# Spatial-gating work moved into the u projection, with a delayed gate and a later low half

A Trainium2 kernel in Tile, reviewed for correctness before it was run.

## The reference

~~~python
import math
import jax, jax.numpy as jnp
from jax import lax
import numpy as np
D_MODEL = 2048
BATCH = 1
SEQ = 256
DEPTH = 1
DEC_BATCH = 1
DEC_SEQ = 64
PAST_LEN = 512
CHUNK = 64
ATTN_WIDTH = 1024
SGU_WIDTH = 1024
HEAD_DIM = 64
N_HEADS = ATTN_WIDTH // HEAD_DIM
N_KV_HEADS = 2
GQA_GROUP = N_HEADS // N_KV_HEADS
WINDOW = 128
N_BAND = WINDOW // CHUNK
N_BUCKETS = 32
MAX_DISTANCE = 128
SGU_CHUNK = 128
SGU_GROUPS = 8
SGU_GROUP_CH = SGU_WIDTH // SGU_GROUPS
D_FF = 4 * D_MODEL
KV_WIDTH = N_KV_HEADS * HEAD_DIM
IN_WIDTH = ATTN_WIDTH + 2 * KV_WIDTH + 2 * SGU_WIDTH
EPS = 1e-6
NEG_INF = -1e30
kernel_name = 'hymba_swa_sink_gmlp_stream_step'
def rmsnorm(x, g):
    xf = x.astype(jnp.float32)
    y = xf * lax.rsqrt(jnp.mean(xf * xf, axis=-1, keepdims=True) + EPS)
    return (y * g.astype(jnp.float32)).astype(x.dtype)
def t5_bucket(n):
    half = N_BUCKETS // 2
    max_exact = half // 2
    offset = jnp.where(n < 0, half, 0)
    a = jnp.abs(n)
    af = jnp.maximum(a, 1).astype(jnp.float32)
    large = max_exact + (jnp.log(af / max_exact) / math.log(MAX_DISTANCE / max_exact)
                         * (half - max_exact)).astype(jnp.int32)
    large = jnp.minimum(large, half - 1)
    return offset + jnp.where(a < max_exact, a, large)
def rel_bias(table, q_pos, k_pos):
    n = q_pos[:, None] - k_pos[None, :]
    b = table[t5_bucket(n)].astype(jnp.float32)
    return jnp.transpose(b, (2, 0, 1)).reshape(N_KV_HEADS, GQA_GROUP, q_pos.shape[0], k_pos.shape[0])
def sink_attention(q, k, v, bias, sinks, valid=None):
    s = jnp.einsum('...qhgd,...khd->...hgqk', q, k).astype(jnp.float32) * (HEAD_DIM ** -0.5) + bias
    if valid is not None:
        s = jnp.where(valid, s, NEG_INF)
    sink = sinks.astype(jnp.float32)[..., None]
    m = jnp.maximum(jnp.max(s, axis=-1), sink)
    p = jnp.exp(s - m[..., None])
    w = p / (jnp.sum(p, axis=-1, keepdims=True) + jnp.exp(sink - m)[..., None])
    return jnp.einsum('...hgqk,...khd->...qhgd', w.astype(v.dtype), v)
def project(x, ln_g, w_in, q_g, k_g):
    lead = x.shape[:-1]
    z = rmsnorm(x, ln_g) @ w_in
    q = z[..., :ATTN_WIDTH].reshape(*lead, N_KV_HEADS, GQA_GROUP, HEAD_DIM)
    k = z[..., ATTN_WIDTH:ATTN_WIDTH + KV_WIDTH].reshape(*lead, N_KV_HEADS, HEAD_DIM)
    v = z[..., ATTN_WIDTH + KV_WIDTH:ATTN_WIDTH + 2 * KV_WIDTH].reshape(*lead, N_KV_HEADS, HEAD_DIM)
    zs = z[..., ATTN_WIDTH + 2 * KV_WIDTH:]
    return rmsnorm(q, q_g), rmsnorm(k, k_g), v, zs
def attn_prompt(q, k, v, table, sinks):
    b, s = q.shape[0], q.shape[1]
    n_c = s // CHUNK
    band = (N_BAND + 1) * CHUNK
    qc = q.reshape(b, n_c, CHUNK, N_KV_HEADS, GQA_GROUP, HEAD_DIM)
    pad = ((0, 0), (N_BAND * CHUNK, 0), (0, 0), (0, 0))
    kc = jnp.pad(k, pad).reshape(b, n_c + N_BAND, CHUNK, N_KV_HEADS, HEAD_DIM)
    vc = jnp.pad(v, pad).reshape(b, n_c + N_BAND, CHUNK, N_KV_HEADS, HEAD_DIM)
    kb = jnp.concatenate([kc[:, i:i + n_c] for i in range(N_BAND + 1)], axis=2)
    vb = jnp.concatenate([vc[:, i:i + n_c] for i in range(N_BAND + 1)], axis=2)
    bias = rel_bias(table, N_BAND * CHUNK + jnp.arange(CHUNK), jnp.arange(band))
    key_pos = jnp.arange(n_c)[:, None] * CHUNK + jnp.arange(band)[None, :] - N_BAND * CHUNK
    valid = (key_pos >= 0).reshape(n_c, 1, 1, 1, band)
    o = sink_attention(qc, kb, vb, bias, sinks, valid)
    return o.reshape(b, s, ATTN_WIDTH)
def attn_sample(q, k_all, v_all, table, sinks):
    b, t = q.shape[0], q.shape[1]
    n_k = k_all.shape[1]
    past = n_k - t
    bias = rel_bias(table, past + jnp.arange(t), jnp.arange(n_k))
    o = sink_attention(q, k_all, v_all, bias, sinks)
    return o.reshape(b, t, ATTN_WIDTH)
def sgu_inputs(zs, g):
    a = jax.nn.gelu(zs)
    return a[..., :SGU_WIDTH], rmsnorm(a[..., SGU_WIDTH:], g)
def sgu_mask(n):
    i = jnp.arange(n)
    return (i[None, :] // CHUNK) <= (i[:, None] // CHUNK)
def sgu_prompt(u, v, w_s, b_s):
    b, s = u.shape[0], u.shape[1]
    nb = s // SGU_CHUNK
    vb = v.reshape(b, nb, SGU_CHUNK, SGU_GROUPS, SGU_GROUP_CH)
    ws = jnp.where(sgu_mask(SGU_CHUNK)[None], w_s, 0)
    sp = jnp.einsum('gij,bnjgc->bnigc', ws, vb) + b_s.T[:, :, None]
    return u * sp.reshape(b, s, SGU_WIDTH)
def sgu_sample(u, v, w_s, b_s):
    b, t = u.shape[0], u.shape[1]
    ws = jnp.where(sgu_mask(t)[None], w_s[:, :t, :t], 0)
    sp = jnp.einsum('gij,bjgc->bigc', ws, v.reshape(b, t, SGU_GROUPS, SGU_GROUP_CH)) + b_s[:, :t].T[:, :, None]
    return u * sp.reshape(b, t, SGU_WIDTH)
def finish(x, attn_o, sgu_o, g_a, g_s, w_out, ln_ffn, w_up, w_down):
    mix = jnp.concatenate([rmsnorm(attn_o, g_a), rmsnorm(sgu_o, g_s)], axis=-1)
    x = x + mix @ w_out
    h = rmsnorm(x, ln_ffn)
    return x + jnp.square(jax.nn.relu(h @ w_up)) @ w_down
def setup_inputs(seed: int = 0) -> dict:
    key = jax.random.key(seed)
    ks = jax.random.split(key, 20)
    f32 = jnp.float32
    cache_len = min(WINDOW, PAST_LEN)
    def nrm(k, shape, scale):
        return jax.random.normal(k, shape, f32) * scale
    def gain(k, shape):
        return 1.0 + 0.05 * jax.random.normal(k, shape, f32)
    return {
        'x_prompt': nrm(ks[0], (BATCH, SEQ, D_MODEL), 1.0),
        'x_sample': nrm(ks[1], (DEC_BATCH, DEC_SEQ, D_MODEL), 1.0),
        'cache_attn_k': nrm(ks[2], (DEPTH, DEC_BATCH, cache_len, N_KV_HEADS, HEAD_DIM), 1.0),
        'cache_attn_v': nrm(ks[3], (DEPTH, DEC_BATCH, cache_len, N_KV_HEADS, HEAD_DIM), 1.0),
        'rel_bias_table': nrm(ks[4], (N_BUCKETS, N_HEADS), 0.5),
        'ln_mix_g': gain(ks[5], (DEPTH, D_MODEL)),
        'w_in': nrm(ks[6], (DEPTH, D_MODEL, IN_WIDTH), D_MODEL ** -0.5),
        'q_norm_g': gain(ks[7], (DEPTH, HEAD_DIM)),
        'k_norm_g': gain(ks[8], (DEPTH, HEAD_DIM)),
        'attn_sinks': nrm(ks[9], (DEPTH, N_KV_HEADS, GQA_GROUP), 0.5),
        'sgu_norm_g': gain(ks[10], (DEPTH, SGU_WIDTH)),
        'sgu_w': nrm(ks[11], (DEPTH, SGU_GROUPS, SGU_CHUNK, SGU_CHUNK), SGU_CHUNK ** -0.5),
        'sgu_b': 1.0 + 0.1 * jax.random.normal(ks[12], (DEPTH, SGU_GROUPS, SGU_CHUNK), f32),
        'out_norm_attn_g': gain(ks[13], (DEPTH, ATTN_WIDTH)),
        'out_norm_sgu_g': gain(ks[14], (DEPTH, SGU_WIDTH)),
        'w_out': nrm(ks[15], (DEPTH, ATTN_WIDTH + SGU_WIDTH, D_MODEL), (ATTN_WIDTH + SGU_WIDTH) ** -0.5),
        'ln_ffn_g': gain(ks[16], (DEPTH, D_MODEL)),
        'w_ffn_up': nrm(ks[17], (DEPTH, D_MODEL, D_FF), D_MODEL ** -0.5),
        'w_ffn_down': nrm(ks[18], (DEPTH, D_FF, D_MODEL), D_FF ** -0.5),
    }
def reference(x_prompt, x_sample, cache_attn_k, cache_attn_v, rel_bias_table, ln_mix_g, w_in,
              q_norm_g, k_norm_g, attn_sinks, sgu_norm_g, sgu_w, sgu_b, out_norm_attn_g,
              out_norm_sgu_g, w_out, ln_ffn_g, w_ffn_up, w_ffn_down):
    xp, xs = x_prompt, x_sample
    keep_p = min(WINDOW, xp.shape[1])
    kp_rows, vp_rows, ks_rows, vs_rows, sgu_rows = [], [], [], [], []
    for l in range(DEPTH):
        q, k, v, zs = project(xp, ln_mix_g[l], w_in[l], q_norm_g[l], k_norm_g[l])
        a_o = attn_prompt(q, k, v, rel_bias_table, attn_sinks[l])
        u, sv = sgu_inputs(zs, sgu_norm_g[l])
        s_o = sgu_prompt(u, sv, sgu_w[l], sgu_b[l])
        kp_rows.append(k[:, -keep_p:])
        vp_rows.append(v[:, -keep_p:])
        xp = finish(xp, a_o, s_o, out_norm_attn_g[l], out_norm_sgu_g[l], w_out[l],
                    ln_ffn_g[l], w_ffn_up[l], w_ffn_down[l])
        q, k, v, zs = project(xs, ln_mix_g[l], w_in[l], q_norm_g[l], k_norm_g[l])
        k_all = jnp.concatenate([cache_attn_k[l], k], axis=1)
        v_all = jnp.concatenate([cache_attn_v[l], v], axis=1)
        a_o = attn_sample(q, k_all, v_all, rel_bias_table, attn_sinks[l])
        u, sv = sgu_inputs(zs, sgu_norm_g[l])
        s_o = sgu_sample(u, sv, sgu_w[l], sgu_b[l])
        ks_rows.append(k)
        vs_rows.append(v)
        sgu_rows.append(sv)
        xs = finish(xs, a_o, s_o, out_norm_attn_g[l], out_norm_sgu_g[l], w_out[l],
                    ln_ffn_g[l], w_ffn_up[l], w_ffn_down[l])
    new_attn_k_prompt = jnp.stack(kp_rows)
    new_attn_v_prompt = jnp.stack(vp_rows)
    new_attn_k_sample = jnp.stack(ks_rows)
    new_attn_v_sample = jnp.stack(vs_rows)
    new_sgu_v_sample = jnp.stack(sgu_rows)
    return (xp, xs, new_attn_k_prompt, new_attn_v_prompt, new_attn_k_sample, new_attn_v_sample, new_sgu_v_sample)
_drawn_inputs = setup_inputs
def setup_inputs(seed=0):
    import zlib
    import numpy as np
    out = dict(_drawn_inputs(seed))
    spreads = {}
    factors = {'attn_sinks': 8.0}
    for name, (base, spread) in spreads.items():
        noise = np.random.default_rng([zlib.crc32(name.encode()), seed]).standard_normal(out[name].shape)
        drawn = base * np.exp(spread * noise) if base else spread * noise
        out[name] = __import__('jax').numpy.asarray(drawn.astype(out[name].dtype))
    for name, factor in factors.items():
        out[name] = (out[name] * factor).astype(out[name].dtype)
    return out
~~~

## The kernel before

This version passed the check below.

~~~python
from contextlib import ExitStack, nullcontext
import concourse.bass as bass
import concourse.tile as tile
from concourse import mybir
from concourse._compat import with_exitstack
from concourse.masks import make_identity
F32 = mybir.dt.float32
F32R = mybir.dt.float32r
I32 = mybir.dt.int32
AF = mybir.ActivationFunctionType
ALU = mybir.AluOpType
AX = mybir.AxisListType
P = 128
T = 320
TP = 384
TT = [(0, 128), (128, 128), (256, 64)]
DM = 2048
KT = DM // P
DFF = 8192
FB = 16
EPS = 1e-6
GELU_A = 0.044715
GELU_S = 0.7978845608028654
HD = 64
@with_exitstack
def hymba_step_kernel(ctx: ExitStack, tc: tile.TileContext, i, o):
    nc = tc.nc
    const = ctx.enter_context(tc.tile_pool(name="const", bufs=1))
    actp = ctx.enter_context(tc.tile_pool(name="actp", bufs=2))
    wp = ctx.enter_context(tc.tile_pool(name="wp", bufs=3))
    sm = ctx.enter_context(tc.tile_pool(name="sm", bufs=2))
    phase1 = ExitStack()
    at = phase1.enter_context(tc.tile_pool(name="at", bufs=2))
    dram = ctx.enter_context(tc.tile_pool(name="dram", bufs=1, space=bass.MemoryType.DRAM))
    ps_acc = ctx.enter_context(tc.tile_pool(name="ps_acc", bufs=2, space=bass.MemoryType.PSUM))
    ps_sc = ctx.enter_context(tc.tile_pool(name="ps_sc", bufs=1, space=bass.MemoryType.PSUM))
    ps_m = ctx.enter_context(tc.tile_pool(name="ps_m", bufs=2, space=bass.MemoryType.PSUM))
    def misc():
        return ps_m.tile([P, 512], F32, name="misc", tag="misc")
    def big(name):
        return actp.tile([P, KT, T], F32R, name=name, tag="A", bufs=2)
    def blk(name, shape, dt=F32):
        return actp.tile(shape, dt, name=name, tag="B", bufs=6)
    xv = i["xT"].rearrange("(kt p) t -> p kt t", p=P)
    xT = const.tile([P, KT, T], F32, name="xT")
    cols = const.tile([P, 58], F32, name="cols")
    g_mix, g_ffn = cols[:, 0:16], cols[:, 16:32]
    g_oa, g_os = cols[:, 32:40], cols[:, 40:48]
    g_q, g_k = cols[:, 48:49], cols[:, 49:50]
    g_sv = cols[:, 50:58]
    tab = const.tile([32, 16], F32, name="tab")
    oneh = sm.tile([32, 255], F32, name="oneh", tag="w1", bufs=3)
    nc.scalar.dma_start(out=cols, in_=i["cols"])
    nc.gpsimd.dma_start(out=oneh, in_=i["onehot"])
    nc.gpsimd.dma_start(out=tab, in_=i["table"])
    ident = const.tile([P, P], F32, name="ident")
    make_identity(nc, ident)
    nhalf = const.tile([P, 16], F32, name="nhalf")
    nc.vector.memset(nhalf, -0.5)
    warm = const.tile([P, 1], F32, name="warm")
    nc.scalar.activation(out=warm, in_=nhalf[:, 0:1], func=AF.Exp)
    idle = sm.tile([P, T], F32, name="idle", tag="w1", bufs=3)
    nc.vector.memset(idle, 0.0)
    warm_ps = misc()
    for _ in range(3):
        nc.tensor.matmul(out=warm_ps[:, 0:256], lhsT=idle[:, 0:128], rhs=idle[:, 0:256], start=True, stop=True)
    inv_1k = const.tile([P, 1], F32, name="inv_1k")
    nc.vector.memset(inv_1k, 1.0 / 1024)
    mean_dm = const.tile([P, P], F32R, name="mean_dm")
    nc.gpsimd.memset(mean_dm.bitcast(F32), 1.0 / DM)
    mean_1k = const.tile([P, P], F32R, name="mean_1k")
    nc.gpsimd.memset(mean_1k.bitcast(F32), 1.0 / 1024)
    mean_hd = const.tile([P, P], F32R, name="mean_hd")
    nc.gpsimd.memset(mean_hd.bitcast(F32), 0.0)
    for h in range(2):
        nc.gpsimd.memset(mean_hd[h * HD:(h + 1) * HD, h * HD:(h + 1) * HD].bitcast(F32), 1.0 / HD)
    hone = const.tile([P, 2], F32, name="hone")
    nc.vector.memset(hone, 0.0)
    nc.vector.memset(hone[0:HD, 0:1], 1.0)
    nc.vector.memset(hone[HD:P, 1:2], 1.0)
    loads, between, steps, narrow, carry = [], [], [], [], []
    def load(out, in_):
        for o_, i_ in [(out, in_)] + [between.pop(0) for _ in range(min(4, len(between)))]:
            with tc.issue_after(loads[-1].ins) if loads else nullcontext():
                loads.append(nc.sync.dma_start(out=o_, in_=i_))
    def halves(raw, hi, lo, pinned=False):
        pin = tc.keep_in_program_order if pinned else lambda ins: ins
        return (pin(nc.scalar.activation(out=hi, in_=raw, func=AF.Copy)).ins,
                pin(nc.vector.tensor_tensor(out=lo, in0=raw, in1=hi.bitcast(F32), op=ALU.subtract)).ins)
    def w_tiles():
        return (wp.tile([P, 4, 256], F32R, name="w_hi", tag="w_hi", bufs=3),
                wp.tile([P, 4, 256], F32R, name="w_lo", tag="w_lo", bufs=3))
    def products(w, k0, nk, c0, ps, rh, rl, deep=None, between_pieces={}):
        wv = w.rearrange("(kt p) n -> p kt n", p=P)
        behind = carry.pop() if carry else None
        steps.clear()
        for a in range(0, nk, 4):
            raw = (deep or wp).tile([P, 4, 256], F32, name="w_raw", tag="w_raw")
            hi, lo = w_tiles()
            load(raw, wv[:, k0 + a:k0 + a + 4, c0:c0 + 256])
            high, low = halves(raw, hi, lo)
            tail = isinstance(ps, list) and a + 4 == nk
            for k, g in [(k, g) for g in range(2) for k in range(4)] if tail else [(k, g) for k in range(4) for g in range(2)]:
                kk = a + k
                for x, (w_, r_) in enumerate(((hi, rh), (hi, rl), (lo, rh))):
                    out = ps[g][:, 0:T] if isinstance(ps, list) else ps[:, g, 0:T]
                    with tc.issue_after(behind) if behind else nullcontext():
                        mm = nc.tensor.matmul(out=out, lhsT=w_[:, k, g * P:(g + 1) * P], rhs=r_(kk),
                                              start=(kk == 0 and x == 0), stop=(kk == nk - 1 and x == 2))
            steps.append((high, low, mm.ins))
            if a // 4 in between_pieces:
                with tc.issue_after(mm.ins):
                    between_pieces[a // 4]()
                    behind = narrow[-1]
                if a + 4 == nk:
                    carry.append(behind)
    def sums(name):
        return sm.tile([P, T], F32, name=name, tag="ssq", bufs=2)
    def acc_tile():
        return ps_acc.tile([P, 2, 512], F32, name="acc", tag="acc")
    def product(w, k0, nk, c0, rh, rl, deep=None, apart=False, **kw):
        ps = [misc(), misc()] if apart else acc_tile()
        products(w, k0, nk, c0, ps, rh, rl, deep=deep, **kw)
        return ps
    def rstd_rows(sq, weight, eps):
        st = misc()
        for t in range(3):
            mm = nc.tensor.matmul(out=st[:, t:t + 1], lhsT=sq[:, t * P:(t + 1) * P], rhs=weight, start=True, stop=True)
        narrow.append(mm.ins)
        r = sm.tile([P, 3], F32, name="r_rows", tag="r_rows")
        nc.vector.tensor_scalar(out=r, in0=st[:, 0:3], scalar1=eps, scalar2=None, op0=ALU.add)
        rs = sm.tile([P, 3], F32, name="rs_rows", tag="rs_rows")
        nc.gpsimd.tensor_tensor(out=rs, in0=r, in1=nhalf[:, 0:3], op=ALU.pow)
        return rs
    def rstd(acc, mean, eps, out):
        hl = sm.tile([P, 2, T], F32R, name="n_hl", tag="w2", bufs=4)
        hi, lo = hl[:, 0], hl[:, 1]
        nc.scalar.activation(out=hi, in_=acc, func=AF.Copy)
        nc.vector.tensor_tensor(out=lo, in0=acc, in1=hi.bitcast(F32), op=ALU.subtract)
        ps = misc()
        nc.tensor.matmul(out=ps[:, 0:T], lhsT=mean, rhs=hi, start=True, stop=False)
        narrow.append(nc.tensor.matmul(out=ps[:, 0:T], lhsT=mean, rhs=lo, start=False, stop=True).ins)
        xt = sm.tile([P, 2, T], F32, name="n_xt", tag="w2", bufs=4)
        x, t = xt[:, 0], xt[:, 1]
        nc.vector.tensor_scalar(out=x, in0=ps[:, 0:T], scalar1=eps, scalar2=3e38, op0=ALU.add, op1=ALU.min)
        nc.vector.tensor_scalar(out=out.bitcast(I32), in0=x.bitcast(I32), scalar1=-0.5, scalar2=float(0x5F3759DF),
                                op0=ALU.mult, op1=ALU.add)
        for _ in range(3):
            nc.vector.tensor_tensor(out=t, in0=out, in1=out, op=ALU.mult)
            nc.vector.scalar_tensor_tensor(out=t, in0=t, scalar=-0.5, in1=x, op0=ALU.mult, op1=ALU.mult)
            nc.vector.scalar_tensor_tensor(out=out, in0=t, scalar=1.5, in1=out, op0=ALU.add, op1=ALU.mult)
        return out
    def spread(rs, out):
        bc = misc()
        for t, (t0, n) in enumerate(TT):
            mm = nc.tensor.matmul(out=bc[:, t0:t0 + n], lhsT=rs[:, t:t + 1].to_broadcast([P, P]),
                                  rhs=ident[:, 0:n], start=True, stop=True)
        narrow.append(mm.ins)
        nc.vector.tensor_copy(out=out, in_=bc[:, 0:T])
        return out
    def rstd_b(name):
        return sm.tile([P, T], F32, name=name, tag="rstd_b", bufs=2)
    def split(src, g, hi, lo, pinned=False):
        pin = tc.keep_in_program_order if pinned else lambda ins: ins
        pin(nc.scalar.activation(out=hi, in_=src, func=AF.Copy, scale=g))
        pin(nc.vector.scalar_tensor_tensor(out=lo, in0=src, scalar=g, in1=hi.bitcast(F32), op0=ALU.mult,
                                           op1=ALU.subtract))
    XH, XL = big("XH"), big("XL")
    xh, xl = (lambda k: XH[:, k]), (lambda k: XL[:, k])
    w_in = i["w_in"]
    qT = blk("qT", [P, 5, 8, 64])
    ao = blk("ao", [P, 8, T])
    kv_ps = acc_tile()
    q0_ps = ps_sc.tile([P, 2, 512], F32, name="q0_ps", tag="s_ps")
    wv = w_in.rearrange("(kt p) n -> p kt n", p=P)
    for a, n in [(a, 1) for a in range(8)] + [(a, 2) for a in range(8, KT, 2)]:
        if a % 4 == 0:
            ahead = blk("w_first", [P, 2, 4, 256])
        raw = ahead[:, :, a % 4:a % 4 + n]
        load(xT[:, a:a + n], xv[:, a:a + n])
        for k in range(n if a else 0):
            load(raw[:, :, k], wv[:, a + k, 0:2048].rearrange("p (j c) -> p j c", j=2)[:, :, 0:256])
        for k in range(a, a + n):
            split(xT[:, k], g_mix[:, k:k + 1], XH[:, k], XL[:, k], pinned=True)
        hi, lo = [t.rearrange("p (j k) c -> p j k c", j=2)[:, :, 0:n] for t in w_tiles()]
        if a:
            high, low = halves(raw, hi, lo, pinned=True)
        else:
            for j in range(2):
                load(raw[:, j, 0], wv[:, 0, j * 1024:j * 1024 + 256])
                high, low = halves(raw[:, j, 0], hi[:, j, 0], lo[:, j, 0], pinned=True)
        for x, (w_, r_) in enumerate(((hi, xh), (hi, xl), (lo, xh))):
            for j, k, g in [(j, k, g) for j in range(2) for k in range(n) for g in range(2)]:
                ps = q0_ps if j == 0 else kv_ps
                mm = nc.tensor.matmul(out=ps[:, g, 0:T], lhsT=w_[:, j, k, g * P:(g + 1) * P], rhs=r_(a + k),
                                      start=(a + k == 0 and x == 0), stop=(a + k == KT - 1 and x == 2))
        steps.append((high, low, mm.ins))
        if a == 5:
            b_ps = misc()
            with tc.issue_after(mm.ins):
                nc.tensor.matmul(out=b_ps[0:16, 0:255], lhsT=tab, rhs=oneh, start=True, stop=True)
        if a == 7:
            b_row = sm.tile([16, 255], F32, name="b_row", tag="w1", bufs=3)
            with tc.issue_after(low):
                nc.vector.tensor_copy(out=b_row, in_=b_ps[0:16, 0:255])
            b_dram = dram.tile([16, 15, 255], F32, name="b_dram")
            nc.gpsimd.dma_start(out=b_dram, in_=b_row[:, None, :].to_broadcast([16, 15, 255]))
    kvx = blk("kvx", [P, 768])
    kn = kvx[:, 0:448]
    vT = kvx[:, 448:768]
    nc.sync.dma_start(out=kn[:, 256:384], in_=i["ckT"])
    kzv = blk("kzv", [P, 1664])
    kz = kzv[:, 0:896].rearrange("p (h k) -> p h k", h=2)
    vz = kzv[:, 896:1664].rearrange("p (x h d) -> p x h d", x=6, h=2)
    cv = i["cv"].rearrange("k (h d) -> k h d", h=2)
    vC = vz[:, 5]
    nc.gpsimd.dma_start(out=vC[0:96], in_=cv[0:96])
    sinks = at.tile([P, 8], F32, name="sinks", bufs=1)
    nc.sync.dma_start(out=sinks, in_=i["sinks"])
    sgb = at.tile([P, 8, P], F32, name="sgb", bufs=1)
    wsT = at.tile([P, 8, P], F32, name="wsT", bufs=1)
    bias = at.tile([P, 2, 4, 192], F32, name="bias", bufs=1)
    HS = 15 * 255
    for hh in range(2):
        for p in range(2):
            for j in range(4):
                src = bass.AP(tensor=b_dram.tensor, offset=b_dram.offset + (4 * j + 2 * hh + p) * HS + 63,
                              ap=[[247, 8], [254, 8], [1, 192]])
                between.append((bias[hh * HD:(hh + 1) * HD, p, j], src))
    between.append((sgb.rearrange("p g i -> p (g i)"), i["sgu_b"].to_broadcast([P, 1024])))
    between.append((wsT, i["sgu_wT"]))
    ssq2 = sm.tile([P, 2, T], F32, name="ssq2", tag="w2", bufs=4)
    for k in range(0, KT, 2):
        sq = sm.tile([P, 2, T], F32, name="sq2", tag="w2", bufs=4) if k else ssq2
        with tc.issue_after(steps[min(8 + k // 2, 11)][0]):
            nc.scalar.activation(out=sq, in_=xT[:, k:k + 2], func=AF.Square)
        if k:
            nc.vector.tensor_tensor(out=ssq2, in0=ssq2, in1=sq, op=ALU.add)
    ssq = sums("ssq")
    nc.vector.tensor_tensor(out=ssq, in0=ssq2[:, 0], in1=ssq2[:, 1], op=ALU.add)
    rk, rx = rstd_b("rk"), rstd_b("rx")
    rq = at.tile([P, 4, 10], F32, name="rq", bufs=1)
    def evict_q(g, q_ps):
        qg = qT[:, :, 2 * g:2 * g + 2]
        nc.vector.tensor_tensor(out=qg.rearrange("p b a t -> p a b t"),
                                in0=q_ps[:, :, 0:T].rearrange("p a (b t) -> p a b t", b=5),
                                in1=rx.rearrange("p (b t) -> p b t", b=5)[:, None].to_broadcast([P, 2, 5, 64]),
                                op=ALU.mult)
        sq = sm.tile([P, 5, 2, 64], F32, name="qsq", tag="w2", bufs=4)
        nc.scalar.activation(out=sq, in_=qg, func=AF.Square)
        return sq
    def norm_q(g, sq):
        st = misc()
        for b in range(5):
            mm = nc.tensor.matmul(out=st[:, 2 * b:2 * b + 2], lhsT=sq[:, b].rearrange("p a t -> p (a t)"), rhs=hone,
                                  start=True, stop=True)
        narrow.append(mm.ins)
        r = at.tile([P, 10], F32, name="r_q", tag="r_q")
        nc.vector.tensor_scalar(out=r, in0=st[:, 0:10], scalar1=HD * EPS, scalar2=None, op0=ALU.add)
        nc.gpsimd.tensor_tensor(out=rq[:, g], in0=r, in1=nhalf[:, 0:10], op=ALU.pow)
    vn = {}
    def values():
        for x, (t0, n) in enumerate(((0, 128), (96, 96), (64, 96), (160, 96), (224, 96))):
            vps = misc()
            narrow.append(nc.tensor.transpose(out=vps[0:n, 0:P], in_=vT[:, t0:t0 + n], identity=ident).ins)
            vn[t0] = vz[:, x]
            nc.vector.tensor_copy(out=vn[t0][0:n], in_=vps[0:n, 0:P].rearrange("k (h d) -> k h d", h=2))
    q1_ps = product(w_in, 0, KT, 256, xh, xl, between_pieces={0: lambda: rstd(ssq, mean_dm, EPS, rx)})
    zk = sm.tile([P, T], F32, name="zk", tag="w2", bufs=4)
    nc.vector.tensor_tensor(out=zk, in0=kv_ps[:, 0, 0:T], in1=rx, op=ALU.mult)
    nc.vector.tensor_tensor(out=vT, in0=kv_ps[:, 1, 0:T], in1=rx, op=ALU.mult)
    ksq = sums("ksq")
    nc.scalar.activation(out=ksq, in_=zk, func=AF.Square)
    q0_sq = evict_q(0, q0_ps)
    q1_sq = []
    def first_norms():
        rstd(ksq, mean_hd, EPS, rk)
        norm_q(0, q0_sq)
        q1_sq.append(evict_q(1, q1_ps))
    def keys():
        for dst, c in ((kn[:, 0:256], slice(0, 256)), (kn[:, 384:448], slice(256, 320))):
            nc.vector.scalar_tensor_tensor(out=dst, in0=zk[:, c], scalar=g_k, in1=rk[:, c], op0=ALU.mult, op1=ALU.mult)
        for h in range(2):
            hs = slice(h * HD, (h + 1) * HD)
            nc.vector.tensor_scalar(out=kz[hs, h], in0=kn[hs], scalar1=g_q[hs], scalar2=None, op0=ALU.mult)
        nc.gpsimd.dma_start(out=kz[HD:P, 0], in_=kz[0:HD, 0])
        nc.gpsimd.dma_start(out=kz[0:HD, 1], in_=kz[HD:P, 1])
        nc.gpsimd.dma_start(out=o["kpT"], in_=kn[:, 128:256])
        nc.gpsimd.dma_start(out=o["ksT"], in_=kn[:, 384:448])
        nc.gpsimd.dma_start(out=o["vpT"], in_=vT[:, 128:256])
        nc.gpsimd.dma_start(out=o["vsT"], in_=vT[:, 256:320])
        values()
    q2_ps = product(w_in, 0, KT, 512, xh, xl,
                    between_pieces={0: first_norms, 1: lambda: norm_q(1, q1_sq[0]), 2: keys})
    nc.gpsimd.dma_start(out=vn[224][0:32], in_=cv[96:P])
    q2_sq = evict_q(2, q2_ps)
    blocks = [
        (0, 0, 64, 128, [(vn[0], 128)]),
        (64, 0, 128, 64, [(vn[0], 128)]),
        (128, 0, 192, 0, [(vn[0], 96), (vn[96], 96)]),
        (192, 64, 192, 0, [(vn[64], 96), (vn[160], 96)]),
        (256, 256, 192, 0, [(vC, 96), (vn[224], 96)]),
    ]
    sinks_pj = sinks.rearrange("x (p j) -> x p j", p=2)
    units = [(b, kv) for kv in range(2) for b in range(5)]
    probs, turned = {}, {}
    def scores(u):
        blk_, kv = units[u]
        q0, k0, nk, b0, parts = blocks[blk_]
        js = slice(2 * kv, 2 * kv + 2)
        s_ps = ps_sc.tile([P, 2, 512], F32, name="s_ps", tag="s_ps")
        for j in range(2):
            a = 2 * (2 * kv + j)
            for p in range(2):
                hs = slice(p * HD, (p + 1) * HD)
                mm = nc.tensor.matmul(out=s_ps[:, p, j * nk:(j + 1) * nk],
                                      lhsT=qT[hs, blk_, a:a + 2].rearrange("p a t -> p (a t)"),
                                      rhs=kz[hs, kv, k0:k0 + nk], start=True, stop=True)
        narrow.append(mm.ins)
        s = at.tile([P, 2, 2, 192], F32, name="s", tag="s", bufs=2)
        if nk < P:
            nc.gpsimd.memset(s[:, :, :, nk:P], 0.0)
        for p in range(2):
            for j in range(2):
                c = 2 * blk_ + p
                nc.vector.scalar_tensor_tensor(out=s[:, p, j, 0:nk], in0=s_ps[:, p, j * nk:(j + 1) * nk],
                                               scalar=rq[:, 2 * kv + j, c:c + 1],
                                               in1=bias[:, p, 2 * kv + j, b0:b0 + nk], op0=ALU.mult, op1=ALU.add)
        m = at.tile([P, 2, 2], F32, name="m", tag="m")
        nc.vector.tensor_reduce(out=m, in_=s[:, :, :, 0:nk], axis=AX.X, op=ALU.max)
        sk = sinks_pj[:, :, js]
        nc.vector.tensor_tensor(out=m, in0=m, in1=sk, op=ALU.max)
        nm = at.tile([P, 2, 2], F32, name="nm", tag="nm")
        nc.vector.tensor_scalar(out=nm, in0=m, scalar1=-1.0, scalar2=None, op0=ALU.mult)
        es = at.tile([P, 2, 2], F32, name="es", tag="es")
        nc.vector.tensor_tensor(out=es, in0=sk, in1=m, op=ALU.subtract)
        nc.scalar.activation(out=es, in_=es, func=AF.Exp)
        den = at.tile([P, 2, 2], F32, name="den", tag="den")
        for p in range(2):
            for j in range(2):
                nc.scalar.activation(out=s[:, p, j, 0:nk], in_=s[:, p, j, 0:nk], func=AF.Exp, bias=nm[:, p, j:j + 1],
                                     accum_out=den[:, p, j:j + 1])
        nc.vector.tensor_tensor(out=den, in0=den, in1=es, op=ALU.add)
        nc.vector.reciprocal(out=den, in_=den)
        nc.gpsimd.tensor_tensor(out=s[:, :, :, 0:nk], in0=s[:, :, :, 0:nk],
                                in1=den[:, :, :, None].to_broadcast([P, 2, 2, nk]), op=ALU.mult)
        probs[u] = s
    def turn(u):
        s, parts = probs.pop(u), blocks[units[u][0]][4]
        turned[u] = []
        for x, (v, n) in enumerate(parts):
            c = sum(n_ for _, n_ in parts[:x])
            pt = at.tile([P, 512], F32, name=f"pt{x}", tag=f"pt{x}", bufs=1)
            pt_ps = misc()
            for p in range(2):
                for j in range(2):
                    mm = nc.tensor.transpose(out=pt_ps[0:n, (2 * p + j) * P:(2 * p + j + 1) * P],
                                             in_=s[:, p, j, c:c + n], identity=ident)
            nc.vector.tensor_copy(out=pt[0:n], in_=pt_ps[0:n])
            turned[u].append((pt, v, n))
        narrow.append(mm.ins)
    def values_of(u):
        blk_, kv = units[u]
        q0, parts = blocks[blk_][0], turned.pop(u)
        o_ps = misc()
        for x, (pt, v, n) in enumerate(parts):
            for p in range(2):
                mm = nc.tensor.matmul(out=o_ps[p * HD:(p + 1) * HD, 0:256], lhsT=v[0:n, kv],
                                      rhs=pt[0:n, p * 256:(p + 1) * 256], start=(x == 0), stop=(x == len(parts) - 1))
        narrow.append(mm.ins)
        nc.scalar.activation(out=ao[:, 4 * kv:4 * kv + 4, q0:q0 + 64],
                             in_=o_ps[:, 0:256].rearrange("p (a q) -> p a q", a=4), func=AF.Copy)
    def attend(i):
        first = True
        for stage, u in ((values_of, i - 2), (scores, i), (turn, i - 1)):
            if 0 <= u < 10:
                with nullcontext() if first else tc.issue_after(narrow[-1]):
                    stage(u)
                first = False
    q3_ps = product(w_in, 0, KT, 768, xh, xl,
                    between_pieces={0: lambda: norm_q(2, q2_sq), 1: lambda: attend(0), 3: lambda: attend(1)})
    q3_sq = evict_q(3, q3_ps)
    def add_square(acc, src, first):
        if first:
            nc.scalar.activation(out=acc[:, 0:T], in_=src, func=AF.Square)
        else:
            sq = sm.tile([P, T], F32, name="sq", tag="w1", bufs=3)
            nc.scalar.activation(out=sq, in_=src, func=AF.Square)
            nc.gpsimd.tensor_tensor(out=acc[:, 0:T], in0=acc[:, 0:T], in1=sq, op=ALU.add)
    def gelu2(ps, out):
        z = sm.tile([P, 2, T], F32, name="z", tag="w2", bufs=4)
        nc.vector.tensor_tensor(out=z, in0=ps[:, :, 0:T], in1=rx[:, None, :].to_broadcast([P, 2, T]), op=ALU.mult)
        c = sm.tile([P, 2, T], F32, name="gc", tag="w2", bufs=4)
        nc.scalar.activation(out=c, in_=z, func=AF.Square)
        nc.vector.tensor_scalar(out=c, in0=c, scalar1=GELU_A, scalar2=1.0, op0=ALU.mult, op1=ALU.add)
        nc.gpsimd.tensor_tensor(out=c, in0=c, in1=z, op=ALU.mult)
        nc.scalar.activation(out=c, in_=c, func=AF.Tanh, scale=GELU_S)
        nc.vector.scalar_tensor_tensor(out=out, in0=c, scalar=1.0, in1=z, op0=ALU.add, op1=ALU.mult)
    gv = blk("gv", [P, 8, T])
    def sums_rows(name):
        t = at.tile([P, TP], F32, name=name, tag="ssq_rows", bufs=1)
        nc.gpsimd.memset(t[:, T:TP], 0.0)
        return t
    acc_v = sums_rows("acc_v")
    for g in range(4):
        v_ps = product(w_in, 0, KT, 2304 + g * 256, xh, xl, between_pieces={
            **({0: lambda: norm_q(3, q3_sq)} if g == 0 else {}),
            1: lambda: attend(2 * g + 2), 3: lambda: attend(2 * g + 3)})
        gelu2(v_ps, gv[:, 2 * g:2 * g + 2])
        for a in range(2 * g, 2 * g + 2):
            add_square(acc_v, gv[:, a], a == 0)
            nc.gpsimd.tensor_scalar(out=gv[:, a], in0=gv[:, a], scalar1=g_sv[:, a:a + 1], scalar2=None, op0=ALU.mult)
    nc.gpsimd.memset(wsT[HD:P, :, 0:HD], 0.0)
    rv = rstd_rows(acc_v, inv_1k, 4 * EPS)
    vnat = blk("vnat", [P, 2, 1024])
    vnat_s = at.tile([P, 1024], F32, name="vnat_s", bufs=1)
    nc.gpsimd.memset(vnat_s[HD:P], 0.0)
    for t, (t0, n) in enumerate(TT):
        for h in range(2):
            vps = misc()
            for a in range(4):
                nc.tensor.transpose(out=vps[0:n, a * P:(a + 1) * P], in_=gv[:, 4 * h + a, t0:t0 + n], identity=ident)
            dst = vnat[:, t] if t < 2 else vnat_s[0:HD]
            nc.scalar.activation(out=dst[:, h * 512:(h + 1) * 512], in_=vps[0:n], func=AF.Copy, scale=rv[0:n, t:t + 1])
    nc.gpsimd.dma_start(out=o["sgu_v"], in_=vnat_s[0:HD])
    for g in range(8):
        sp_ps = misc()
        cs = slice(g * P, (g + 1) * P)
        for b in range(2):
            nc.tensor.matmul(out=sp_ps[:, b * P:(b + 1) * P], lhsT=vnat[:, b, cs], rhs=wsT[:, g], start=True, stop=True)
        nc.tensor.matmul(out=sp_ps[:, 256:T], lhsT=vnat_s[:, cs], rhs=wsT[:, g, 0:HD], start=True, stop=True)
        nc.vector.tensor_tensor(out=gv[:, g, 0:256].rearrange("p (b i) -> p b i", b=2),
                                in0=sp_ps[:, 0:256].rearrange("p (b i) -> p b i", b=2),
                                in1=sgb[:, g, None, :].to_broadcast([P, 2, P]), op=ALU.add)
        nc.vector.tensor_tensor(out=gv[:, g, 256:T], in0=sp_ps[:, 256:T], in1=sgb[:, g, 0:HD], op=ALU.add)
    acc_s = sums("acc_s")
    rs_a, rm_a = [], rstd_b("rm_a")
    u_pieces = {0: {1: lambda: attend(10), 3: lambda: attend(11)}, 3: {0: lambda: rs_a.append(rstd_rows(acc_a, inv_1k, EPS)), 2: lambda: spread(rs_a[0], rm_a)}}
    SH = SL = None
    for g in range(4):
        u_ps = product(w_in, 0, KT, 1280 + g * 256, xh, xl, between_pieces=u_pieces.get(g, {}))
        if g == 0:
            acc_a = sums_rows("acc_a")
            AH, AL = blk("AH", [P, 8, T], F32R), blk("AL", [P, 8, T], F32R)
            SH, SL = blk("SH", [P, 8, T], F32R), blk("SL", [P, 8, T], F32R)
        for x in range(2):
            a, (high, low, _) = 2 * g + x, steps[2 * x + 1]
            with tc.issue_after(high), tc.issue_after(low):
                split(ao[:, a], g_oa[:, a:a + 1], AH[:, a], AL[:, a])
        for x, a in enumerate(range(3 * g, min(3 * g + 3, 8))):
            with tc.issue_after(steps[x][0]):
                add_square(acc_a, ao[:, a], a == 0)
        gu = sm.tile([P, 2, T], F32, name="gu", tag="w2", bufs=4)
        gelu2(u_ps, gu)
        sp = gv[:, 2 * g:2 * g + 2]
        nc.vector.scalar_tensor_tensor(out=sp, in0=sp, scalar=0.5, in1=gu, op0=ALU.mult, op1=ALU.mult)
        for a in range(2 * g, 2 * g + 2):
            add_square(acc_s, gv[:, a], a == 0)
            split(gv[:, a], g_os[:, a:a + 1], SH[:, a], SL[:, a])
    phase1.close()
    wf = ctx.enter_context(tc.tile_pool(name="wf", bufs=7))
    H2H, H2L = big("H2H"), big("H2L")
    acc_x = sums("acc_x")
    rm_s = rstd_b("rm_s")
    for half, (hi, lo, rm) in enumerate(((AH, AL, rm_a), (SH, SL, rm_s))):
        for g in range(8):
            ps = product(i["w_out"], 8 * half, 8, g * 256, lambda k: hi[:, k], lambda k: lo[:, k], wf)
            t = sm.tile([P, 2, T], F32, name="to", tag="w2", bufs=4)
            nc.vector.tensor_tensor(out=t, in0=ps[:, :, 0:T], in1=rm[:, None, :].to_broadcast([P, 2, T]), op=ALU.mult)
            x1 = xT[:, 2 * g:2 * g + 2]
            nc.vector.tensor_tensor(out=x1, in0=x1, in1=t, op=ALU.add)
            if half == 0 and g == 2:
                rstd(acc_s, mean_1k, EPS, rm_s)
            if half == 1:
                for k in range(2 * g, 2 * g + 2):
                    split(xT[:, k], g_ffn[:, k:k + 1], H2H[:, k], H2L[:, k])
                    add_square(acc_x, xT[:, k], k == 0)
    r2 = rstd(acc_x, mean_dm, EPS, rstd_b("r2"))
    hh_, hl_ = (lambda k: H2H[:, k]), (lambda k: H2L[:, k])
    yv = o["yT"].rearrange("(kt p) t -> p kt t", p=P)
    nb = DFF // (FB * P)
    for b in range(nb):
        FH = [blk(f"FH{h}", [P, 8, T], F32R) for h in range(2)]
        FL = [blk(f"FL{h}", [P, 8, T], F32R) for h in range(2)]
        for g in range(FB // 2):
            ps = product(i["w_up"], 0, KT, (b * FB + 2 * g) * P, hh_, hl_, wf)
            t = sm.tile([P, 2, T], F32, name="tf", tag="w2", bufs=4)
            nc.vector.scalar_tensor_tensor(out=t, in0=ps[:, :, 0:T], scalar=0.0, in1=r2[:, None, :].to_broadcast([P, 2, T]),
                                           op0=ALU.max, op1=ALU.mult)
            nc.scalar.activation(out=t, in_=t, func=AF.Square)
            fs = slice(2 * (g % 4), 2 * (g % 4) + 2)
            fh, fl = FH[g // 4][:, fs], FL[g // 4][:, fs]
            nc.scalar.activation(out=fh, in_=t, func=AF.Copy)
            nc.vector.tensor_tensor(out=fl, in0=t, in1=fh.bitcast(F32), op=ALU.subtract)
        fh_, fl_ = (lambda k: FH[k // 8][:, k % 8]), (lambda k: FL[k // 8][:, k % 8])
        for g in range(8):
            last, end = b == nb - 1, b == nb - 1 and g == 7
            ps = product(i["w_down"], b * FB, FB, g * 256, fh_, fl_, wf, apart=end)
            parts = [(2 * g, 1, ps[0][:, None, 0:T]), (2 * g + 1, 1, ps[1][:, None, 0:T])] if end else \
                [(2 * g, 2, ps[:, :, 0:T])]
            for a, n, p in parts:
                nc.vector.tensor_tensor(out=xT[:, a:a + n], in0=xT[:, a:a + n], in1=p, op=ALU.add)
                if last:
                    nc.sync.dma_start(out=yv[:, a:a + n], in_=xT[:, a:a + n])
def _onehot():
    import numpy as np
    lo = [0, 1, 2, 3, 4, 5, 6, 7, 8, 12, 16, 23, 32, 46, 64, 91]
    e = np.zeros((32, 255), np.float32)
    for m in range(255):
        n = 191 - m
        b = max(x for x in range(16) if lo[x] <= abs(n))
        e[b + (16 if n < 0 else 0), m] = 1.0
    return e
_OUTS = {"yT": [2048, 320], "kpT": [128, 128], "ksT": [128, 64], "vpT": [128, 128], "vsT": [128, 64],
         "sgu_v": [64, 1024]}
def kernel(**inputs):
    import numpy as np
    import concourse.bacc as _bacc
    from concourse.bass_utils import run_bass_kernel_spmd as _run
    f = {k: np.asarray(v) for k, v in inputs.items()}
    c = np.ascontiguousarray
    def col(g, n):
        return g.reshape(n, 128).T
    sink = f["attn_sinks"][0].reshape(4, 2, 2)
    feeds = {
        "xT": c(np.concatenate([f["x_prompt"][0], f["x_sample"][0]], 0).T),
        "cols": c(np.concatenate([
            col(f["ln_mix_g"][0], 16), col(f["ln_ffn_g"][0], 16),
            col(f["out_norm_attn_g"][0], 8), col(f["out_norm_sgu_g"][0], 8),
            np.tile(f["q_norm_g"][0], 2)[:, None], np.tile(f["k_norm_g"][0], 2)[:, None],
            col(f["sgu_norm_g"][0], 8)], 1)),
        "ckT": c(f["cache_attn_k"][0, 0].reshape(128, 128).T),
        "cv": c(f["cache_attn_v"][0, 0].reshape(128, 128)),
        "sinks": c(np.repeat(sink.transpose(1, 2, 0).reshape(2, 8), 64, 0)),
        "onehot": _onehot(),
        "table": c(f["rel_bias_table"]),
        "sgu_b": c(f["sgu_b"][0].reshape(1, 1024)),
        "sgu_wT": c(f["sgu_w"][0].transpose(2, 0, 1)),
        "w_in": c(f["w_in"][0]),
        "w_out": c(f["w_out"][0]),
        "w_up": c(f["w_ffn_up"][0]),
        "w_down": c(f["w_ffn_down"][0]),
    }
    nc = _bacc.Bacc("TRN2", target_bir_lowering=False, num_devices=1)
    i = {k: nc.dram_tensor("in_" + k, v.shape, mybir.dt.from_np(v.dtype), kind="ExternalInput").ap()
         for k, v in feeds.items()}
    o = {k: nc.dram_tensor("out_" + k, s, F32, kind="ExternalOutput").ap() for k, s in _OUTS.items()}
    with tile.TileContext(nc, schedule_with_timeline_sim=True) as tc:
        hymba_step_kernel(tc, i, o)
    r = _run(nc, [{"in_" + k: v for k, v in feeds.items()}], core_ids=[0]).results[0]
    g = {k: np.asarray(r["out_" + k]) for k in _OUTS}
    y = c(g["yT"].T)
    def heads(a):
        return c(a.T).reshape(1, 1, a.shape[1], 2, 64)
    return (y[0:256].reshape(1, 256, 2048), y[256:320].reshape(1, 64, 2048),
            heads(g["kpT"]), heads(g["vpT"]), heads(g["ksT"]), heads(g["vsT"]),
            g["sgu_v"].reshape(1, 1, 64, 1024))
~~~

## The change

The row transposes of the gating values and the spatial matmuls used to run as one block between the v and u projections. They now run as narrow pieces between the weight chunks of the u products, so TensorE keeps streaming wide matmuls while ScalarE and VectorE empty the small PSUM tiles. The gating multiply for a group is taken one group later, when its spatial rows are ready. `SL` is computed during the first half of the output projection, so the six shared activation slots still suffice.

~~~diff
--- before.py
+++ after.py
@@ -410,56 +410,77 @@
         for a in range(2 * g, 2 * g + 2):
             add_square(acc_v, gv[:, a], a == 0)
             nc.gpsimd.tensor_scalar(out=gv[:, a], in0=gv[:, a], scalar1=g_sv[:, a:a + 1], scalar2=None, op0=ALU.mult)
     nc.gpsimd.memset(wsT[HD:P, :, 0:HD], 0.0)
-    rv = rstd_rows(acc_v, inv_1k, 4 * EPS)
     vnat = blk("vnat", [P, 2, 1024])
     vnat_s = at.tile([P, 1024], F32, name="vnat_s", bufs=1)
     nc.gpsimd.memset(vnat_s[HD:P], 0.0)
-    for t, (t0, n) in enumerate(TT):
-        for h in range(2):
-            vps = misc()
+    rv = []
+    def by_rows(*ths):
+        for t, h in ths:
+            (t0, n), vps = TT[t], misc()
             for a in range(4):
-                nc.tensor.transpose(out=vps[0:n, a * P:(a + 1) * P], in_=gv[:, 4 * h + a, t0:t0 + n], identity=ident)
+                mm = nc.tensor.transpose(out=vps[0:n, a * P:(a + 1) * P], in_=gv[:, 4 * h + a, t0:t0 + n],
+                                         identity=ident)
             dst = vnat[:, t] if t < 2 else vnat_s[0:HD]
-            nc.scalar.activation(out=dst[:, h * 512:(h + 1) * 512], in_=vps[0:n], func=AF.Copy, scale=rv[0:n, t:t + 1])
-    nc.gpsimd.dma_start(out=o["sgu_v"], in_=vnat_s[0:HD])
-    for g in range(8):
-        sp_ps = misc()
-        cs = slice(g * P, (g + 1) * P)
-        for b in range(2):
-            nc.tensor.matmul(out=sp_ps[:, b * P:(b + 1) * P], lhsT=vnat[:, b, cs], rhs=wsT[:, g], start=True, stop=True)
-        nc.tensor.matmul(out=sp_ps[:, 256:T], lhsT=vnat_s[:, cs], rhs=wsT[:, g, 0:HD], start=True, stop=True)
-        nc.vector.tensor_tensor(out=gv[:, g, 0:256].rearrange("p (b i) -> p b i", b=2),
-                                in0=sp_ps[:, 0:256].rearrange("p (b i) -> p b i", b=2),
-                                in1=sgb[:, g, None, :].to_broadcast([P, 2, P]), op=ALU.add)
-        nc.vector.tensor_tensor(out=gv[:, g, 256:T], in0=sp_ps[:, 256:T], in1=sgb[:, g, 0:HD], op=ALU.add)
+            nc.scalar.activation(out=dst[:, h * 512:(h + 1) * 512], in_=vps[0:n], func=AF.Copy,
+                                 scale=rv[0][0:n, t:t + 1])
+        narrow.append(mm.ins)
+        if ths[-1] == (2, 1):
+            nc.gpsimd.dma_start(out=o["sgu_v"], in_=vnat_s[0:HD])
+    def spatial(*gs):
+        for g in gs:
+            sp_ps = misc()
+            cs = slice(g * P, (g + 1) * P)
+            for b in range(2):
+                nc.tensor.matmul(out=sp_ps[:, b * P:(b + 1) * P], lhsT=vnat[:, b, cs], rhs=wsT[:, g], start=True,
+                                 stop=True)
+            mm = nc.tensor.matmul(out=sp_ps[:, 256:T], lhsT=vnat_s[:, cs], rhs=wsT[:, g, 0:HD], start=True, stop=True)
+            nc.vector.tensor_tensor(out=gv[:, g, 0:256].rearrange("p (b i) -> p b i", b=2),
+                                    in0=sp_ps[:, 0:256].rearrange("p (b i) -> p b i", b=2),
+                                    in1=sgb[:, g, None, :].to_broadcast([P, 2, P]), op=ALU.add)
+            nc.vector.tensor_tensor(out=gv[:, g, 256:T], in0=sp_ps[:, 256:T], in1=sgb[:, g, 0:HD], op=ALU.add)
+        narrow.append(mm.ins)
+    def last_values():
+        attend(11)
+        with tc.issue_after(narrow[-1]):
+            rv.append(rstd_rows(acc_v, inv_1k, 4 * EPS))
     acc_s = sums("acc_s")
     rs_a, rm_a = [], rstd_b("rm_a")
-    u_pieces = {0: {1: lambda: attend(10), 3: lambda: attend(11)}, 3: {0: lambda: rs_a.append(rstd_rows(acc_a, inv_1k, EPS)), 2: lambda: spread(rs_a[0], rm_a)}}
-    SH = SL = None
+    u_pieces = {
+        0: {1: lambda: attend(10), 3: last_values},
+        1: {0: lambda: by_rows((0, 0), (1, 0)), 1: lambda: by_rows((2, 0), (0, 1)),
+            2: lambda: by_rows((1, 1), (2, 1)), 3: lambda: spatial(0, 1)},
+        2: {0: lambda: spatial(2, 3), 1: lambda: spatial(4, 5), 2: lambda: spatial(6, 7)},
+        3: {0: lambda: rs_a.append(rstd_rows(acc_a, inv_1k, EPS)), 2: lambda: spread(rs_a[0], rm_a)}}
+    gus = {}
+    def gate(g):
+        sp = gv[:, 2 * g:2 * g + 2]
+        nc.vector.scalar_tensor_tensor(out=sp, in0=sp, scalar=0.5, in1=gus[g], op0=ALU.mult, op1=ALU.mult)
+        for a in range(2 * g, 2 * g + 2):
+            add_square(acc_s, gv[:, a], a == 0)
+            nc.scalar.activation(out=SH[:, a], in_=gv[:, a], func=AF.Copy, scale=g_os[:, a:a + 1])
     for g in range(4):
         u_ps = product(w_in, 0, KT, 1280 + g * 256, xh, xl, between_pieces=u_pieces.get(g, {}))
         if g == 0:
             acc_a = sums_rows("acc_a")
             AH, AL = blk("AH", [P, 8, T], F32R), blk("AL", [P, 8, T], F32R)
-            SH, SL = blk("SH", [P, 8, T], F32R), blk("SL", [P, 8, T], F32R)
+            SH = blk("SH", [P, 8, T], F32R)
         for x in range(2):
             a, (high, low, _) = 2 * g + x, steps[2 * x + 1]
             with tc.issue_after(high), tc.issue_after(low):
                 split(ao[:, a], g_oa[:, a:a + 1], AH[:, a], AL[:, a])
         for x, a in enumerate(range(3 * g, min(3 * g + 3, 8))):
             with tc.issue_after(steps[x][0]):
                 add_square(acc_a, ao[:, a], a == 0)
-        gu = sm.tile([P, 2, T], F32, name="gu", tag="w2", bufs=4)
-        gelu2(u_ps, gu)
-        sp = gv[:, 2 * g:2 * g + 2]
-        nc.vector.scalar_tensor_tensor(out=sp, in0=sp, scalar=0.5, in1=gu, op0=ALU.mult, op1=ALU.mult)
-        for a in range(2 * g, 2 * g + 2):
-            add_square(acc_s, gv[:, a], a == 0)
-            split(gv[:, a], g_os[:, a:a + 1], SH[:, a], SL[:, a])
+        if g:
+            gate(g - 1)
+        gus[g] = sm.tile([P, 2, T], F32, name="gu", tag="w2", bufs=4)
+        gelu2(u_ps, gus[g])
+    gate(3)
     phase1.close()
     wf = ctx.enter_context(tc.tile_pool(name="wf", bufs=7))
+    SL = blk("SL", [P, 8, T], F32R)
     H2H, H2L = big("H2H"), big("H2L")
     acc_x = sums("acc_x")
     rm_s = rstd_b("rm_s")
     for half, (hi, lo, rm) in enumerate(((AH, AL, rm_a), (SH, SL, rm_s))):
@@ -468,8 +489,11 @@
             t = sm.tile([P, 2, T], F32, name="to", tag="w2", bufs=4)
             nc.vector.tensor_tensor(out=t, in0=ps[:, :, 0:T], in1=rm[:, None, :].to_broadcast([P, 2, T]), op=ALU.mult)
             x1 = xT[:, 2 * g:2 * g + 2]
             nc.vector.tensor_tensor(out=x1, in0=x1, in1=t, op=ALU.add)
+            if half == 0:
+                nc.vector.scalar_tensor_tensor(out=SL[:, g], in0=gv[:, g], scalar=g_os[:, g:g + 1],
+                                               in1=SH[:, g].bitcast(F32), op0=ALU.mult, op1=ALU.subtract)
             if half == 0 and g == 2:
                 rstd(acc_s, mean_1k, EPS, rm_s)
             if half == 1:
                 for k in range(2 * g, 2 * g + 2):
~~~

## The check

The check is the build for the chip, then a run in the instruction-level simulator with its race detector on. The run must end, and the outputs must be finite and agree with the reference within bounds. The ways it can end:

A. it passes
B. a data race: two accesses to the same memory (SBUF, PSUM or DRAM) that nothing orders, a PSUM bank conflict among them
C. a semaphore race: a wait that different increments can meet, or an increment or clear that is not ordered with a wait and can change what the wait sees
D. deadlock or hang: instructions wait on each other for ever, whether the build finds the cycle, the simulator stops, or the run times out
E. NaN or inf turns up in an output or on the way
F. wrong values: finite, but they differ from the reference by more than the check allows
G. a read of memory that was never written or still holds another tile's data, or an access out of bounds
H. the build refuses the kernel: no space, an operand or instruction that the hardware rules do not allow, or a check of the builder such as low-precision accumulation
I. the chip stops the program with an error

## The review, before the run

**Tag B slots (`bufs=6`), the riskiest resource.** By first write, the late order is `ao`, `gv`, `AH`, `AL`, `vnat`, `SH`, `SL`.
- `AH` and `AL` are first written after u group 0, and `vnat` by `by_rows((0, 0), (1, 0))` in group 1. `SH` follows in `gate(0)` after group 1.
- `kvx` is finished after `keys`. `qT` is last read by `scores(9)` in `attend(9)`, and `kzv` by `values_of(9)` in `attend(11)`, inside u group 0.
- While `kzv` is still held, the set is `kzv, ao, gv, AH, AL, vnat`, which is six. Once it goes, `SH` makes six again.
- `SL` needs a seventh, but its first write comes in the output projection. `vnat` was last read by `spatial(6, 7)` in u group 2, and `ao` is finished too.
- `AH` depends only on attention output and on `steps` of group 0, not on `vnat`, so first-write order gives no cycle. The FH/FL tiles later find `ao`, `gv`, `AH` and `AL` free.

**Tag w2 (`bufs=4`).** `gus[g-1]` now lives into the next trip. The worst normal set is `gu(g-1)`, `z`, `c`, `gu(g)`, which is four. If `gate(0)` ran late, `gu2` would wait for it. `gate(0)` needs only `spatial(0, 1)`, already issued on TensorE before group 2, so the wait ends.

**Other rings.**
- `ssq_rows` has one slot. `acc_v` is last read by `rstd_rows` in `last_values` (group 0, piece 3), and `acc_a` is created after that product.
- `rs_rows` has two slots, for `rv[0]` and `rs_a[0]`.
- `rstd_b` has two: `rm_a` replaces `rk`, and `rm_s` replaces `rx` after the last `gelu2`.

**PSUM.** The banks are `ps_acc` 4, `ps_sc` 2 and `ps_m` 2, eight in all and unchanged. Each `by_rows` or `spatial` piece takes two `misc` tiles, and later pieces wait for evacuation. The ScalarE evacuation needs `rv[0]`, produced from group 0, and a `vnat` slot. Neither depends on TensorE work behind the stall. Three `start=True` matmuls share one `sp_ps` bank. The Trainium skill's "PSUM — Partial Sum Buffer" says a starting matmul clears status bits, not data, and nothing accumulates here, so this is safe.

**Order of pieces.**
- The six `(t, h)` pairs are each covered once in pieces 0 to 2 of group 1, before any `spatial` overwrites `gv`. The write-after-read on `gv` is tracked by Tile.
- `spatial` covers 0,1, then 2,3, 4,5 and 6,7. `gate(0)` follows group 1, `gate(1)` group 2, `gate(2)` group 3, and `gate(3)` the loop, so each gate's rows are ready in program order.
- `ths[-1] == (2, 1)` is true only in the last piece, after `(2, 0)` was emitted, so the `sgu_v` DMA depends on both halves of `vnat_s`.
- Every piece appends to `narrow`, so `behind = narrow[-1]` and `carry` name the right TensorE instruction. `last_values` chains `rstd_rows` behind `attend(11)`.

**Late low half.** `SL[:, g]` is written for all eight `g` in half 0. It reads `gv` and `SH`, both final after `gate(3)`, and half 1 reads it afterwards. The arithmetic matches the old `split`, with output still F32R and in1 `SH[:, g].bitcast(F32)`.

**Pool close.** `sgb`, `wsT`, `vnat_s` and `acc_a` have their last uses before `phase1.close()`. The `wf` pool is the same size, so space is unchanged.

**Initialisation and shapes.** `vnat_s[HD:P]` and the lower block of `wsT` are still zeroed. `sp_ps` columns 0:320 are fully written, and `vps[0:n]` is written over all 512 columns.

**Names.** `SH`, `acc_a` and `rv[0]` are bound late, and each is assigned before its closure runs.

**Least trusted place:** the tag B ring around `vnat`, `SH` and `SL`, which has no spare slot during the u loop. The counts close.

Chances: A 0.92, B 0.01, C 0.005, D 0.03, E 0.005, F 0.01, G 0.01, H 0.008, I 0.002.

Forecast: A.

## The result

The version passed the check.

## An earlier try

An earlier version of this change gave wrong values:

~~~text
output 0 (1, 256, 2048): relative error 5.210e-01 (under 2e-2 is asked for); farthest at (0, 21, 1496): 1.4376477003097534 for -3.7110190391540527
output 1 (1, 64, 2048): relative error 5.077e-01 (under 2e-2 is asked for); farthest at (0, 27, 1068): 1.4154932498931885 for 6.318535804748535
output 2 (1, 1, 128, 2, 64): relative error 4.516e-07 (under 2e-2 is asked for); farthest at (0, 0, 7, 0, 25): -0.6547700762748718 for -0.6547726988792419
output 3 (1, 1, 128, 2, 64): relative error 4.472e-07 (under 2e-2 is asked for); farthest at (0, 0, 92, 0, 29): 1.0039998292922974 for 1.0040029287338257
output 4 (1, 1, 64, 2, 64): relative error 4.542e-07 (under 2e-2 is asked for); farthest at (0, 0, 29, 1, 8): 1.3250125646591187 for 1.325009822845459
output 5 (1, 1, 64, 2, 64): relative error 4.475e-07 (under 2e-2 is asked for); farthest at (0, 0, 37, 0, 18): 0.0151796480640769 for 0.015182003378868103
output 6 (1, 1, 64, 1024): relative error 4.680e-01 (under 2e-2 is asked for); farthest at (0, 0, 56, 81): 11.549025535583496 for 4.380916595458984
~~~

From that version to this one:

~~~diff
--- before.py
+++ after.py
@@ -452,6 +452,13 @@
             2: lambda: by_rows((1, 1), (2, 1)), 3: lambda: spatial(0, 1)},
         2: {0: lambda: spatial(2, 3), 1: lambda: spatial(4, 5), 2: lambda: spatial(6, 7)},
         3: {0: lambda: rs_a.append(rstd_rows(acc_a, inv_1k, EPS)), 2: lambda: spread(rs_a[0], rm_a)}}
+    gus = {}
+    def gate(g):
+        sp = gv[:, 2 * g:2 * g + 2]
+        nc.vector.scalar_tensor_tensor(out=sp, in0=sp, scalar=0.5, in1=gus[g], op0=ALU.mult, op1=ALU.mult)
+        for a in range(2 * g, 2 * g + 2):
+            add_square(acc_s, gv[:, a], a == 0)
+            nc.scalar.activation(out=SH[:, a], in_=gv[:, a], func=AF.Copy, scale=g_os[:, a:a + 1])
     for g in range(4):
         u_ps = product(w_in, 0, KT, 1280 + g * 256, xh, xl, between_pieces=u_pieces.get(g, {}))
         if g == 0:
@@ -465,13 +472,11 @@
         for x, a in enumerate(range(3 * g, min(3 * g + 3, 8))):
             with tc.issue_after(steps[x][0]):
                 add_square(acc_a, ao[:, a], a == 0)
-        gu = sm.tile([P, 2, T], F32, name="gu", tag="w2", bufs=4)
-        gelu2(u_ps, gu)
-        sp = gv[:, 2 * g:2 * g + 2]
-        nc.vector.scalar_tensor_tensor(out=sp, in0=sp, scalar=0.5, in1=gu, op0=ALU.mult, op1=ALU.mult)
-        for a in range(2 * g, 2 * g + 2):
-            add_square(acc_s, gv[:, a], a == 0)
-            nc.scalar.activation(out=SH[:, a], in_=gv[:, a], func=AF.Copy, scale=g_os[:, a:a + 1])
+        if g:
+            gate(g - 1)
+        gus[g] = sm.tile([P, 2, T], F32, name="gu", tag="w2", bufs=4)
+        gelu2(u_ps, gus[g])
+    gate(3)
     phase1.close()
     wf = ctx.enter_context(tc.tile_pool(name="wf", bufs=7))
     SL = blk("SL", [P, 8, T], F32R)
~~~

## Which parts matter

Each of these was run through the same check:

- the change without its part at lines 414 to 414 (from `rv = rstd_rows(acc_v, inv_1k, 4 * EPS)`) of the kernel before: passed the check

## Why

**The order on `gv` is what keeps the numbers right.** One buffer holds three values in turn: scaled v, the spatial rows, the gated product. Each block of it must be transposed, then overwritten by `spatial`, then gated. Tile orders overlapping accesses by the order in which the code issues them, so this code order is the contract.

- The six `by_rows` pairs run in pieces 0 to 2 of u trip 1 and read all eight blocks.
- `spatial(0, 1)` is piece 3 of trip 1. Pieces 0 to 2 of trip 2 hold `spatial(2, 3)`, `spatial(4, 5)` and `spatial(6, 7)`.
- `gate(g - 1)` stands after the product of trips 1 to 3, so `gate(0)` follows all pieces of trip 1 and `gate(1)` all pieces of trip 2. `gate(3)` follows the loop.

**The earlier try decides this point.** There trip g gated group g itself.

- The gate in trip 0 multiplied blocks 0 and 1 before trip 1 transposed them, so channels 0 to 255 of `sgu_v` carried v times gelu(u).
- With u near unit normal, the mean square of gelu(u) − 1 is about 0.425 − 0.564 + 1 = 0.861. Over a quarter of the channels, the root of 0.25 × 0.861 is 0.464. The report says 4.680e-01, if its relative error is a ratio of norms.
- The farthest element is channel 81, in block 0. Its ratio, 11.549 to 4.381, is 2.64, which is what a gate with u near 2.65 gives.
- The gate in trip 1 came after the transposes but before `spatial(2, 3)`, so blocks 2 and 3 also ended up ungated. `acc_s` summed the wrong rows, and outputs 0 and 1 followed.
- The keys and values, outputs 2 to 5, never pass through `gv` and stayed at about 4.5e-07.

The dependencies tracked in that version were faithful to a wrong program order, so it produced finite wrong values.

**Tag `"B"`, six slots.** The late first writes go `AH`, `AL` (after trip 0's product), `vnat` (trip 1), `SH` (`gate(0)`), `SL` (output projection). At `vnat` the holders are at most `kzv, ao, gv, AH, AL, vnat`. `kzv` ends with `values_of(9)` in `attend(11)`, which makes room for `SH`. Had `SL` stayed inside the gate, it would have been the seventh while `ao` and `vnat` were both in use. It would have had to wait for a release after `spatial(6, 7)`; whether that stalls or only delays was not run.

**Late `SL`.** `gv` and `SH` come from `actp`, so they outlive `phase1.close()`, and nothing writes either after `gate(3)`. The eight trips of half 0 cover `SL[:, g]` for all eight rows. The earlier try already had this form, and its errors are explained without it.

**Tag `"w2"`, four slots.** With the gate one trip late, `gu(g-1)`, `z`, `c` and `gu(g)` can fill the ring. `gate(g - 1)` stands before `gelu2`, so the old `gu` has its last reader in code before the next group's tiles.

**The run with a part left out.** Keeping line 414 adds an early `rstd_rows` whose result is discarded when `rv = []` rebinds the name. It passed, so the extra call is harmless. It says nothing about the order of gates, since `last_values` still computes the value that is used.

**Not settled.** No run varies the slot counts or the `issue_after` chains, and no timing is shown. That those places hold rests on the code and the two passes, of this version and of the run with line 414 kept.

## On a chip

A simulator pass leaves open whether the chip runs the new interleaving of narrow pieces with the same numbers and no error. The Trainium skill's "PSUM — Partial Sum Buffer" says two engines on one bank and quadrant at once raise a hardware error and can damage data. Here that rests on the ordering Tile emits, and no chip run is shown.

## The review in hindsight

The forecast was right. The deciding step is the passage on the order of pieces: "`gate(0)` follows group 1, `gate(1)` group 2, `gate(2)` group 3, and `gate(3)` the loop, so each gate's rows are ready in program order", together with the check that all six pairs come "before any `spatial` overwrites `gv`". The first of those orders is what the earlier try lacked; it already had the second, though its gate in trip 0 ran ahead of the transposes.

Its ranking of risk was less apt. It named the tag B ring as the least trusted place and closed the gate order in one sentence. The demonstrated failure sat in the gate order: a gate in its own trip gives wrong values in code that still builds and runs to its end. Saying what a gate one trip earlier would do, namely multiply blocks that trip 1 has yet to transpose, would have put the weight where it belonged.

The slot counts it gave for `"B"`, `"w2"`, `ssq_rows`, `rs_rows` and `rstd_b` agree with the code.

## What to carry to other kernels

When work is moved from one block into the pieces of a later loop, list for each buffer updated in place the value it must hold at every read, and check that every consumer in the loop still stands in the code after the producer of that value and before the next write over it. Dependency tracking follows the order of the code, so a consumer left one trip too early can yield finite wrong values and may draw no complaint from the tools other than the comparison with the reference. When one does go wrong, the size of the error and the place of the worst element can name the slice: here a quarter of the channels, each off by the gate, predicts 0.464 against the reported 0.468.
